# Attention pairs: probability transposes for the two unshared query tiles spread over four row groups and PSUM banks 1–4

A Trainium2 kernel in raw Bass, reviewed for correctness before it was run.

## The reference

~~~python
import jax, jax.numpy as jnp
from jax import lax
import numpy as np
D_MODEL = 1024
BATCH = 1
SEQ = 512
DEPTH = 2
CHUNK = 64
N_MIXERS = 2
GLA_HEADS = 4
GLA_DK = D_MODEL // 2
GLA_DV = D_MODEL
GLA_DK_HEAD = GLA_DK // GLA_HEADS
GLA_DV_HEAD = GLA_DV // GLA_HEADS
GLA_GATE_RANK = 16
GLA_GATE_TAU = 16.0
GLA_IN_WIDTH = 2 * GLA_DK + 2 * GLA_DV + GLA_GATE_RANK
ATT_HEADS = 16
ATT_HEAD_DIM = D_MODEL // ATT_HEADS
LEFT_CHUNKS = 8
BAND = (LEFT_CHUNKS + 1) * CHUNK
MAX_REL = 128
N_REL = 2 * MAX_REL + 1
D_FF = 4 * D_MODEL
DEEPNORM_ALPHA = (2.0 * DEPTH) ** 0.25
DEEPNORM_BETA = (8.0 * DEPTH) ** -0.25
LN_EPS = 1e-5
RMS_EPS = 1e-6
NEG_INF = -1e30
N_GLA_LAYERS = (DEPTH + 1) // 2
N_ATT_LAYERS = DEPTH // 2
def layer_norm(x, g, b):
    xf = x.astype(jnp.float32)
    mu = jnp.mean(xf, -1, keepdims=True)
    var = jnp.mean(jnp.square(xf - mu), -1, keepdims=True)
    return ((xf - mu) * lax.rsqrt(var + LN_EPS)).astype(x.dtype) * g + b
def gla_mixer(u, w_in, w_gk2, b_gk, g_norm, w_out):
    B_, S_, _ = u.shape
    nC = S_ // CHUNK
    proj = u @ w_in
    q, k, v, g, gk_lr = jnp.split(
        proj, [GLA_DK, 2 * GLA_DK, 2 * GLA_DK + GLA_DV, 2 * GLA_DK + 2 * GLA_DV], axis=-1)
    log_a = jax.nn.log_sigmoid((gk_lr @ w_gk2 + b_gk).astype(jnp.float32)) / GLA_GATE_TAU
    def to_chunks(t, hd):
        return t.reshape(B_, nC, CHUNK, GLA_HEADS, hd).transpose(0, 3, 1, 2, 4)
    qc = to_chunks(q.astype(jnp.float32), GLA_DK_HEAD) * (GLA_DK_HEAD ** -0.5)
    kc = to_chunks(k.astype(jnp.float32), GLA_DK_HEAD)
    vc = to_chunks(v.astype(jnp.float32), GLA_DV_HEAD)
    cum = jnp.cumsum(to_chunks(log_a, GLA_DK_HEAD), axis=3)
    e_pos = jnp.exp(cum)
    e_neg = jnp.exp(-cum)
    q_fwd = qc * e_pos
    a_fwd = jnp.einsum('bhntd,bhnsd->bhnts', q_fwd, kc * e_neg)
    a_bwd = jnp.einsum('bhntd,bhnsd->bhnts', qc * e_neg, kc * e_pos)
    lower = jnp.tril(jnp.ones((CHUNK, CHUNK), dtype=bool))
    o_intra = jnp.einsum('bhnts,bhnsv->bhntv', jnp.where(lower, a_fwd, a_bwd), vc)
    k_to_end = kc * jnp.exp(cum[:, :, :, -1:, :] - cum)
    chunk_decay = jnp.exp(cum[:, :, :, -1, :])
    def step(state, inp):
        qs, ke, vv, dec = inp
        o = jnp.einsum('bhtk,bhkv->bhtv', qs, state)
        state = state * dec[..., None] + jnp.einsum('bhtk,bhtv->bhkv', ke, vv)
        return state, o
    s0 = jnp.zeros((B_, GLA_HEADS, GLA_DK_HEAD, GLA_DV_HEAD), jnp.float32)
    _, o_inter = lax.scan(step, s0, (jnp.moveaxis(q_fwd, 2, 0), jnp.moveaxis(k_to_end, 2, 0),
                                     jnp.moveaxis(vc, 2, 0), jnp.moveaxis(chunk_decay, 2, 0)))
    o = o_intra + jnp.moveaxis(o_inter, 0, 2)
    o = o * lax.rsqrt(jnp.mean(jnp.square(o), -1, keepdims=True) + RMS_EPS)
    o = o * g_norm.astype(jnp.float32)[None, :, None, None, :]
    o = o.transpose(0, 2, 3, 1, 4).reshape(B_, S_, GLA_DV).astype(u.dtype)
    return (o * jax.nn.silu(g)) @ w_out
def chunk_attention(u, w_in, b_in, rel_bias, w_out):
    B_, S_, _ = u.shape
    nC = S_ // CHUNK
    q, k, v = jnp.split(u @ w_in + b_in, 3, axis=-1)
    def heads(t):
        return t.reshape(B_, S_, ATT_HEADS, ATT_HEAD_DIM).transpose(0, 2, 1, 3)
    pad = LEFT_CHUNKS * CHUNK
    qc = (heads(q) * (ATT_HEAD_DIM ** -0.5)).reshape(B_, ATT_HEADS, nC, CHUNK, ATT_HEAD_DIM)
    kp = jnp.pad(heads(k), ((0, 0), (0, 0), (pad, 0), (0, 0)))
    vp = jnp.pad(heads(v), ((0, 0), (0, 0), (pad, 0), (0, 0)))
    key_valid = jnp.arange(S_ + pad) >= pad
    rel = jnp.clip(pad + jnp.arange(CHUNK)[:, None] - jnp.arange(BAND)[None, :], -MAX_REL, MAX_REL) + MAX_REL
    bias = rel_bias.astype(jnp.float32)[:, rel]
    def one_chunk(inp):
        qi, start = inp
        kb = lax.dynamic_slice_in_dim(kp, start, BAND, axis=2)
        vb = lax.dynamic_slice_in_dim(vp, start, BAND, axis=2)
        mb = lax.dynamic_slice_in_dim(key_valid, start, BAND)
        s = jnp.einsum('bhtd,bhjd->bhtj', qi, kb).astype(jnp.float32) + bias
        p = jax.nn.softmax(jnp.where(mb, s, NEG_INF), axis=-1).astype(vb.dtype)
        return jnp.einsum('bhtj,bhjd->bhtd', p, vb)
    o = lax.map(one_chunk, (jnp.moveaxis(qc, 2, 0), jnp.arange(nC) * CHUNK))
    o = o.transpose(1, 0, 3, 2, 4).reshape(B_, S_, D_MODEL)
    return o @ w_out
def squared_relu_mlp(u, w1, w2):
    return jnp.square(jax.nn.relu(u @ w1)) @ w2
def first_inputs(seed: int = 0) -> dict:
    key = jax.random.key(seed)
    ks = jax.random.split(key, 16)
    nrm = lambda k, shape, s: jax.random.normal(k, shape, jnp.float32) * s
    D = D_MODEL
    return {
        "x": nrm(ks[0], (BATCH, SEQ, D), 1.0),
        "c": nrm(ks[1], (BATCH, D), 1.0),
        "w_ada": nrm(ks[2], (DEPTH, D, 6 * D), 0.1 * D ** -0.5),
        "b_ada": nrm(ks[3], (DEPTH, 6 * D), 0.02),
        "ln_g": 1.0 + nrm(ks[4], (DEPTH, 2, D), 0.02),
        "ln_b": nrm(ks[5], (DEPTH, 2, D), 0.02),
        "gla_w_in": nrm(ks[6], (N_GLA_LAYERS, D, GLA_IN_WIDTH), D ** -0.5),
        "gla_w_gk2": nrm(ks[7], (N_GLA_LAYERS, GLA_GATE_RANK, GLA_DK), GLA_GATE_RANK ** -0.5),
        "gla_b_gk": nrm(ks[8], (N_GLA_LAYERS, GLA_DK), 0.1),
        "gla_g_norm": 1.0 + nrm(ks[9], (N_GLA_LAYERS, GLA_HEADS, GLA_DV_HEAD), 0.02),
        "gla_w_out": nrm(ks[10], (N_GLA_LAYERS, GLA_DV, D), DEEPNORM_BETA * GLA_DV ** -0.5),
        "att_w_in": nrm(ks[11], (N_ATT_LAYERS, D, 3 * D), D ** -0.5),
        "att_b_in": nrm(ks[12], (N_ATT_LAYERS, 3 * D), 0.02),
        "att_rel_bias": nrm(ks[13], (N_ATT_LAYERS, ATT_HEADS, N_REL), 0.2),
        "att_w_out": nrm(ks[14], (N_ATT_LAYERS, D, D), DEEPNORM_BETA * D ** -0.5),
        "ff_w1": nrm(jax.random.fold_in(ks[15], 0), (DEPTH, D, D_FF), D ** -0.5),
        "ff_w2": nrm(jax.random.fold_in(ks[15], 1), (DEPTH, D_FF, D), DEEPNORM_BETA * D_FF ** -0.5),
    }
def first_block(x, c, w_ada, b_ada, ln_g, ln_b, gla_w_in, gla_w_gk2, gla_b_gk, gla_g_norm, gla_w_out,
              att_w_in, att_b_in, att_rel_bias, att_w_out, ff_w1, ff_w2):
    c_act = jax.nn.silu(c)
    for i in range(DEPTH):
        mods = jnp.split(c_act @ w_ada[i] + b_ada[i], 6, axis=-1)
        sh1, sc1, g1, sh2, sc2, g2 = [m[:, None, :] for m in mods]
        u = x * (1.0 + sc1) + sh1
        j = i // N_MIXERS
        if i % N_MIXERS == 0:
            y = gla_mixer(u, gla_w_in[j], gla_w_gk2[j], gla_b_gk[j], gla_g_norm[j], gla_w_out[j])
        else:
            y = chunk_attention(u, att_w_in[j], att_b_in[j], att_rel_bias[j], att_w_out[j])
        x = layer_norm(DEEPNORM_ALPHA * x + (1.0 + g1) * y, ln_g[i, 0], ln_b[i, 0])
        u = x * (1.0 + sc2) + sh2
        y = squared_relu_mlp(u, ff_w1[i], ff_w2[i])
        x = layer_norm(DEEPNORM_ALPHA * x + (1.0 + g2) * y, ln_g[i, 1], ln_b[i, 1])
    return x
HGRN_HEADS = 4
HGRN_KEY = 128
HGRN_VAL = 128
HGRN_KW = HGRN_HEADS * HGRN_KEY
HGRN_VW = HGRN_HEADS * HGRN_VAL
HGRN_CHUNK = 64
POOL_WINDOWS = (2, 4, 8, 16)
POOL_GROUP = 128
POOL_WIDTH = POOL_GROUP * len(POOL_WINDOWS)
FOX_HEADS = 16
FOX_HEAD_DIM = 64
FOX_WIDTH = FOX_HEADS * FOX_HEAD_DIM
FOX_BLOCK = 128
EVEN_IN = 2 * HGRN_KW + 2 * HGRN_VW + 2 * POOL_WIDTH
EVEN_MIX = HGRN_VW + POOL_WIDTH
ODD_IN = 4 * FOX_WIDTH + FOX_HEADS
N_EVEN = (DEPTH + 1) // 2
N_ODD = DEPTH // 2
EPS = 1e-6
def rms_norm(x, g):
    xf = x.astype(jnp.float32)
    y = xf * lax.rsqrt(jnp.mean(xf * xf, axis=-1, keepdims=True) + EPS)
    return (y * g.astype(jnp.float32)).astype(x.dtype)
def hgrn2_chunked(q, k, v, logf):
    b_, s_, h_, kd = q.shape
    vd = v.shape[-1]
    nc = s_ // HGRN_CHUNK
    def to_chunks(t):
        return t.reshape(b_, nc, HGRN_CHUNK, h_, t.shape[-1]).transpose(1, 0, 3, 2, 4)
    causal = jnp.tril(jnp.ones((HGRN_CHUNK, HGRN_CHUNK), dtype=bool))
    def step(state, inp):
        qc, kc, vc, gc = inp
        cum = jnp.cumsum(gc, axis=2)
        diff = cum[:, :, :, None, :] - cum[:, :, None, :, :]
        decay = jnp.where(causal[:, :, None], jnp.exp(jnp.minimum(diff, 0.0)), 0.0)
        scores = jnp.einsum('bhtk,bhsk,bhtsk->bhts', qc, kc, decay)
        out = (jnp.einsum('bhts,bhsv->bhtv', scores, vc)
               + jnp.einsum('bhtk,bhkv->bhtv', qc * jnp.exp(cum), state))
        last = cum[:, :, -1:, :]
        state = (jnp.exp(last[:, :, 0, :])[..., None] * state
                 + jnp.einsum('bhsk,bhsv->bhkv', kc * jnp.exp(last - cum), vc))
        return state, out
    s0 = jnp.zeros((b_, h_, kd, vd), jnp.float32)
    _, out = lax.scan(step, s0, (to_chunks(q), to_chunks(k), to_chunks(v), to_chunks(logf)))
    return out.transpose(1, 0, 3, 2, 4).reshape(b_, s_, h_, vd)
def multiscale_pool(u):
    b_, s_, _ = u.shape
    groups = u.reshape(b_, s_, len(POOL_WINDOWS), POOL_GROUP)
    csum = jnp.cumsum(groups, axis=1)
    csum = jnp.concatenate([jnp.zeros_like(csum[:, :1]), csum], axis=1)
    pos = jnp.arange(s_)
    outs = []
    for gi, w in enumerate(POOL_WINDOWS):
        cg = csum[:, :, gi]
        lagged = jnp.concatenate([jnp.zeros((b_, w - 1, POOL_GROUP), cg.dtype), cg[:, :s_ - w + 1]], axis=1)
        count = jnp.minimum(pos + 1, w).astype(cg.dtype)[None, :, None]
        outs.append((cg[:, 1:] - lagged) / count - groups[:, :, gi])
    return jnp.stack(outs, axis=2)
def even_mixer(h, w_in, lower, onorm_g, pool_w, pool_scale, w_out):
    b_, s_, _ = h.shape
    proj = (h @ w_in).astype(jnp.float32)
    cuts = [HGRN_KW, 2 * HGRN_KW, 2 * HGRN_KW + HGRN_VW, 2 * HGRN_KW + 2 * HGRN_VW,
            2 * HGRN_KW + 2 * HGRN_VW + POOL_WIDTH]
    q, f, i, g_a, u, g_b = jnp.split(proj, cuts, axis=-1)
    lb = lower.astype(jnp.float32)
    forget = lb + (1.0 - lb) * jax.nn.sigmoid(f)
    logf = jnp.log(forget)
    key = 1.0 - forget
    kh = lambda t: t.reshape(b_, s_, HGRN_HEADS, HGRN_KEY)
    o_a = hgrn2_chunked(kh(q), kh(key), i.reshape(b_, s_, HGRN_HEADS, HGRN_VAL), kh(logf))
    o_a = rms_norm(o_a, onorm_g.reshape(HGRN_HEADS, HGRN_VAL)).reshape(b_, s_, HGRN_VW) * jax.nn.silu(g_a)
    pooled = multiscale_pool(u)
    o_b = jnp.einsum('bsgc,gcd->bsgd', pooled, pool_w.astype(jnp.float32)).reshape(b_, s_, POOL_WIDTH)
    o_b = o_b * pool_scale.astype(jnp.float32) * jax.nn.silu(g_b)
    mixed = jnp.concatenate([o_a, o_b], axis=-1).astype(h.dtype)
    return mixed @ w_out
def odd_mixer(h, w_in, b_f, qnorm_g, knorm_g, w_out):
    b_, s_, _ = h.shape
    proj = (h @ w_in).astype(jnp.float32)
    q, k, v, g, fl = jnp.split(proj, [FOX_WIDTH, 2 * FOX_WIDTH, 3 * FOX_WIDTH, 4 * FOX_WIDTH], axis=-1)
    hd = lambda t: t.reshape(b_, s_, FOX_HEADS, FOX_HEAD_DIM)
    q = rms_norm(hd(q), qnorm_g).transpose(0, 2, 1, 3)
    k = rms_norm(hd(k), knorm_g).transpose(0, 2, 1, 3)
    v = hd(v).transpose(0, 2, 1, 3)
    logf = jax.nn.log_sigmoid(fl + b_f.astype(jnp.float32))
    cumf = jnp.cumsum(logf, axis=1).transpose(0, 2, 1)
    scale = FOX_HEAD_DIM ** -0.5
    outs = []
    for blk in range(s_ // FOX_BLOCK):
        q0 = blk * FOX_BLOCK
        q1 = q0 + FOX_BLOCK
        logits = (jnp.einsum('bhqd,bhkd->bhqk', q[:, :, q0:q1], k[:, :, :q1]) * scale
                  + cumf[:, :, q0:q1, None] - cumf[:, :, None, :q1])
        mask = jnp.arange(q0, q1)[:, None] >= jnp.arange(q1)[None, :]
        probs = jax.nn.softmax(jnp.where(mask, logits, -jnp.inf), axis=-1)
        outs.append(jnp.einsum('bhqk,bhkd->bhqd', probs, v[:, :, :q1]))
    o = jnp.concatenate(outs, axis=2).transpose(0, 2, 1, 3).reshape(b_, s_, FOX_WIDTH)
    o = o * jax.nn.silu(g)
    return o.astype(h.dtype) @ w_out
def second_inputs(seed: int = 0) -> dict:
    key = jax.random.key(seed)
    ks = jax.random.split(key, 16)
    nrm = jax.random.normal
    f32 = jnp.float32
    return {
        'x': nrm(ks[0], (BATCH, SEQ, D_MODEL), f32),
        'c': nrm(ks[1], (BATCH, D_MODEL), f32),
        'norm_g': 1.0 + 0.05 * nrm(ks[2], (DEPTH, D_MODEL), f32),
        'ada_w': 0.5 * D_MODEL ** -0.5 * nrm(ks[3], (DEPTH, D_MODEL, 3 * D_MODEL), f32),
        'ada_b': 0.02 * nrm(ks[4], (DEPTH, 3 * D_MODEL), f32),
        'hgrn_lb': 0.1 * nrm(ks[5], (DEPTH + 1, HGRN_KW), f32),
        'even_w_in': D_MODEL ** -0.5 * nrm(ks[6], (N_EVEN, D_MODEL, EVEN_IN), f32),
        'hgrn_onorm_g': 1.0 + 0.05 * nrm(ks[7], (N_EVEN, HGRN_VW), f32),
        'pool_w': POOL_GROUP ** -0.5 * nrm(ks[8], (N_EVEN, len(POOL_WINDOWS), POOL_GROUP, POOL_GROUP), f32),
        'pool_scale': 1.0 + 0.05 * nrm(ks[9], (N_EVEN, POOL_WIDTH), f32),
        'even_w_out': EVEN_MIX ** -0.5 * nrm(ks[10], (N_EVEN, EVEN_MIX, D_MODEL), f32),
        'odd_w_in': D_MODEL ** -0.5 * nrm(ks[11], (N_ODD, D_MODEL, ODD_IN), f32),
        'fox_b_f': jax.random.uniform(ks[12], (N_ODD, FOX_HEADS), f32, 1.0, 4.0),
        'fox_qnorm_g': 1.0 + 0.05 * nrm(ks[13], (N_ODD, FOX_HEAD_DIM), f32),
        'fox_knorm_g': 1.0 + 0.05 * nrm(ks[14], (N_ODD, FOX_HEAD_DIM), f32),
        'odd_w_out': FOX_WIDTH ** -0.5 * nrm(ks[15], (N_ODD, FOX_WIDTH, D_MODEL), f32),
    }
def second_block(x, c, norm_g, ada_w, ada_b, hgrn_lb, even_w_in, hgrn_onorm_g, pool_w, pool_scale,
              even_w_out, odd_w_in, fox_b_f, fox_qnorm_g, fox_knorm_g, odd_w_out):
    lower = jnp.cumsum(jax.nn.softmax(hgrn_lb.astype(jnp.float32), axis=0), axis=0)
    cond = jax.nn.silu(c)
    for l in range(DEPTH):
        mod = cond @ ada_w[l] + ada_b[l]
        shift, scale, gate = jnp.split(mod, 3, axis=-1)
        h = rms_norm(x, norm_g[l]) * (1.0 + scale[:, None, :]) + shift[:, None, :]
        j = l // 2
        if l % 2 == 0:
            y = even_mixer(h, even_w_in[j], lower[l], hgrn_onorm_g[j], pool_w[j], pool_scale[j], even_w_out[j])
        else:
            y = odd_mixer(h, odd_w_in[j], fox_b_f[j], fox_qnorm_g[j], fox_knorm_g[j], odd_w_out[j])
        x = x + gate[:, None, :] * y
    return x
def setup_inputs(seed=0):
    out = dict(first_inputs(seed))
    for name, value in second_inputs(seed + 1).items():
        if name != "x":
            out[name + "_2"] = value
    return out
def reference(
    x, c, w_ada, b_ada, ln_g, ln_b, gla_w_in, gla_w_gk2, gla_b_gk, gla_g_norm, gla_w_out,
    att_w_in, att_b_in, att_rel_bias, att_w_out, ff_w1, ff_w2, c_2, norm_g_2, ada_w_2, ada_b_2,
    hgrn_lb_2, even_w_in_2, hgrn_onorm_g_2, pool_w_2, pool_scale_2, even_w_out_2, odd_w_in_2,
    fox_b_f_2, fox_qnorm_g_2, fox_knorm_g_2, odd_w_out_2,
):
    x = first_block(
        x, c, w_ada, b_ada, ln_g, ln_b, gla_w_in, gla_w_gk2, gla_b_gk, gla_g_norm, gla_w_out,
        att_w_in, att_b_in, att_rel_bias, att_w_out, ff_w1, ff_w2,
    )
    return second_block(
        x, c_2, norm_g_2, ada_w_2, ada_b_2, hgrn_lb_2, even_w_in_2, hgrn_onorm_g_2, pool_w_2,
        pool_scale_2, even_w_out_2, odd_w_in_2, fox_b_f_2, fox_qnorm_g_2, fox_knorm_g_2,
        odd_w_out_2,
    )
_drawn_inputs = setup_inputs
def setup_inputs(seed=0):
    import zlib
    import numpy as np
    out = dict(_drawn_inputs(seed))
    spreads = {}
    factors = {'gla_b_gk': 6.422,
     'gla_g_norm': 8.0,
     'att_b_in': 7.44,
     'att_rel_bias': 7.17,
     'norm_g_2': 2.943,
     'ada_b_2': 2.992,
     'hgrn_lb_2': 7.488,
     'hgrn_onorm_g_2': 7.82,
     'pool_scale_2': 8.0,
     'fox_qnorm_g_2': 8.0,
     'fox_knorm_g_2': 8.0}
    for name, (base, spread) in spreads.items():
        noise = np.random.default_rng([zlib.crc32(name.encode()), seed]).standard_normal(out[name].shape)
        drawn = base * np.exp(spread * noise) if base else spread * noise
        out[name] = __import__('jax').numpy.asarray(drawn.astype(out[name].dtype))
    for name, factor in factors.items():
        out[name] = (out[name] * factor).astype(out[name].dtype)
    return out
~~~

## The kernel before

This version passed the check below.

Parts that the change does not touch are left out, as marked.

~~~python
from contextlib import ExitStack
import concourse.bass as bass
from concourse import mybir
F32 = mybir.dt.float32
F32R = mybir.dt.float32r
U32 = mybir.dt.uint32
ALU = mybir.AluOpType
ACT = mybir.ActivationFunctionType
AX = mybir.AxisListType.X
P = 128
SEQ = 512
D = 1024
ST = SEQ // P
KT = D // P
COLS = 512
HK = 4
FF = 4 * D
FB = FF // COLS
CH = 64
NC = SEQ // CH
DEPTH = 2
ALPHA = (2.0 * DEPTH) ** 0.25
LN_EPS = 1e-5
RMS_EPS = 1e-6
GLA_H, GLA_DK, GLA_DV, GLA_R, GLA_TAU = 4, 128, 256, 16, 16.0
HEADS, HD = 16, 64
POOLS = (2, 4, 8, 16)
LEVELS = (32, 16, 8, 4, 2, 1)
MAX_REL = 128
NEG = -1e30
RING0, RING = 4, 6
GATE1, GATE2, SHIFT1, SCALE1, SHIFT2, SCALE2 = (KT * i for i in range(6))
ROWS = {}
# ... lines 34 to 39 left out
NV = (_n + P - 1) // P
def build(nc, T, out):
    ctx = ExitStack()
    def sb(name, shape, dt=F32, where=None):
        return (where or ctx).enter_context(nc.sbuf_tensor(name, shape, dt))
    def sem(name):
        return ctx.enter_context(nc.semaphore(name))
    with ctx:
        banks = ctx.enter_context(nc.psum_tensor("bank", [P, 8, COLS], F32))
        bank = [banks[:, i, :] for i in range(8)]
        raw = sb("raw", [P, 2, HK, COLS])
        wsp = sb("wsp", [P, 2, 2, HK, COLS], F32R)
# ... lines 52 to 92 left out
        PANELS = [("gla_in", 6), ("gla_out", 2), ("ff0", None), ("att_in", 6), ("att_out", 2), ("ff1", None),
                  ("even_in", 6), ("even_out", 2), ("odd_in", 8), ("odd_out", 2)]
        PANELS_N = dict(PANELS)
# ... lines 96 to 99 left out
        W = {"gla_in": kview(T["gla_w_in"][0]), "gla_out": kview(T["gla_w_out"][0]),
# ... lines 101 to 117 left out
        SPLIT = ("hid_ff0", "in_att_in", "hid_ff1", "in_even_in", "in_odd_in")
# ... lines 119 to 132 left out
        FS = {}
# ... lines 134 to 173 left out
        WAVE = [(k, t) for w in range(HK) for k in range(HK) for t in range(ST) if max(k, t) == w]
        LAST_FIRST = ((0, 0), (1, 0), (2, 0), (0, 1), (1, 1), (2, 1), (3, 0), (3, 1))
# ... lines 176 to 262 left out
        def pe_first_row(pe):
            pe.wait_ge(cond_made, 3)
            for bk in (ROW_BANK, COPY_BANK):
                for k in range(KT):
                    mm = pe.matmul(banks[:, bk + k // ST, k % ST * P:k % ST * P + P],
                                   csil[:, k:k + 1].broadcast_to([P, P]), ident[:, :], start=True, stop=True)
                mm.then_inc(cond_made, 1)
        GLA_T = (0, 1, 4, 4, 5, 6, 7, 4)
# ... lines 271 to 316 left out
        GCOLS = SEQ // 2
        def group_at(g, k):
            return bank[ST + 2 * g + k // 2][:, k % 2 * GCOLS:k % 2 * GCOLS + GCOLS]
        NEED = {"hid_ff0": 2, "in_att_in": 1, "hid_ff1": 1, "in_even_in": 1, "in_odd_in": 1}
# ... lines 321 to 334 left out
        LAST_COLUMN = [(k, t) for k in (0, 1) for t in range(ST - 1)] + [(0, ST - 1), (1, ST - 1)] + [(k, t) for k in (2, 3) for t in range(ST)]
        TURN_AT = {"in_even_in": 2, "in_odd_in": 3}
# ... lines 337 to 406 left out
        U_READ = (None, None, None, None, 1, 2, 3, 4, 6, 8, 9, 10)
# ... lines 408 to 440 left out
        NORMED = {"hid_ff0": (1, 2), "in_att_in": (3, 4), "hid_ff1": (5, 6), "in_even_in": (10, 12), "in_odd_in": (13, 14)}
# ... lines 442 to 472 left out
        def sp_ff(sp, l):
            s, hid = FS[f"ff{l}"], TS[f"hid_ff{l}"]
            b = base[f"ff{l}"]
            def ada_tiles(m, blocks, peel=False):
                for k in blocks:
                    if not peel:
                        sp.wait_ge(s["ada_used"], RING * m + k - RING + 1)
# ... lines 480 to 518 left out
        def pe_ff(pe, l):
# ... lines 520 to 538 left out
            def down_tile(h, j, slot, t, bk, start=True, stop=True, high_first=False, span=(0, 3 * HK)):
                order = [(k, a, c) for k in range(HK) for a, c in PASSES]
                if high_first:
                    pe.wait_ge(hi_made, j + 1)
                    order = [(k, a, 0) for k in range(HK) for a in range(2)] + [(k, 0, 1) for k in range(HK)]
                for n, (k, a, c) in list(enumerate(order))[slice(*span)]:
                    if t == 0 and (c if high_first else n % 3 == 0):
                        low_ready(pe, j, k)
# ... lines 547 to 635 left out
        def dve_ff(dve, l, bias, one, gate, ln_at, before_pair, affine):
# ... lines 637 to 651 left out
            def add(i, n, peel=False):
                c = slice(n * COLS, n * COLS + COLS)
                for t in range(ST):
                    y = x[:, t, c]
# ... lines 656 to 665 left out
            def settle(n, t):
                c = slice(n * COLS, n * COLS + COLS)
                dchain(dve, dve.tensor_tensor(x[:, t, c], x[:, t, c], gate[:, c], ALU.mult))
                dchain(dve, dve.scalar_tensor_tensor(tok[:, t, c], tok[:, t, c], ALPHA, x[:, t, c], ALU.mult, ALU.add))
            def add_pair(n, t, settled=False):
                c, m = slice(n * COLS, n * COLS + COLS), ST * n + t
                if t < 3:
                    dve.wait_ge(s["ff2_tile"], 6 * (FB - 2) + 3 * n + t + 1)
# ... lines 674 to 736 left out
        def halves_of_last(t):
            return [slice(0, COLS), slice(COLS, D)] if t == ST - 1 else [slice(0, D)]
        def act_normalised(act, name, t, ready):
            act.wait_ge(var_made, norm0[name] + t + 1)
# ... lines 741 to 752 left out
        def dve_mix(dve, t, n, y, gate):
            c = slice(n * COLS, n * COLS + COLS)
            z = tok[:, t, c]
            dchain(dve, dve.tensor_tensor(y, y, gate[:, c], ALU.mult))
# ... lines 757 to 793 left out
        LOW_ROW = 32
# ... lines 795 to 809 left out
        GROUP = D // 4
        X_BANK, ROW_BANK, COPY_BANK = 4, 6, 1
# ... lines 812 to 923 left out
        cumd = nc.dram_tensor("cumd", (HEADS, SEQ), F32, kind="Internal").ap()
        rowd = nc.dram_tensor("rowd", (4, 16, P), F32, kind="Internal").ap()
# ... lines 926 to 935 left out
        RS = {n: {"x": sem(f"x_made_{n}")} for n in ("even_in", "odd_in")}
# ... lines 937 to 940 left out
        FIRST = [at + k for k in range(KT) for at in (SHIFT1, SCALE1)]
        AFTER = [*range(GATE1, SHIFT1), *range(SHIFT2, N0)]
        NCONST = 12 + max(POOLS) + 3 * len(LEVELS)
        PIECE = ((0, 0), (1, 0), (0, 1), (1, 1), (2, 0), (3, 0), (2, 1), (3, 1))
        GLA_S, GLA_D, GLA_O, GLA_KV = 0, 2, 4, 6
        GLA_PANEL = (0, 1, 2, 4, 3, 5)
# ... lines 947 to 953 left out
        def gla_pe(pe):
# ... lines 955 to 995 left out
            def scores(h):
                pe.wait_ge(s["qk"], 4 * h + 4)
                pe.wait_ge(s["keTs"], h + 1)
                for b, kk, qq in ((0, gkf[:, h % 2], gq[:, h]), (1, gkb[:, h % 2], gqb[:, h % 2])):
                    for n in range(NC):
                        cc = slice(n * CH, n * CH + CH)
                        mm = pe.matmul(bank[GLA_S + b][n % 2 * CH:n % 2 * CH + CH, cc], kk[:, cc], qq[:, cc], start=True, stop=True)
                mm.then_inc(s["a"], 1)
            def chunk_states(h, part):
# ... lines 1005 to 1012 left out
                for n in range(4 * part, min(4 * part + 4, NC - 1)):
                    pp = slice((n % 2) * CH, (n % 2) * CH + CH)
                    mm = pe.matmul(gla_kv(n), gke[pp, h % 2, n // 2 * P:n // 2 * P + P], gv[pp, n // 2, h * GLA_DV:h * GLA_DV + GLA_DV],
                                   start=True, stop=True)
                mm.then_inc(s["kv"], 1)
            def output(h):
# ... lines 1019 to 1025 left out
                for n in range(1, NC):
                    r = slice((n % 2) * CH, (n % 2) * CH + CH)
                    mm = pe.matmul(gla_o(h, n // 2)[r, :], gq[:, h, n * CH:n * CH + CH], gst[:, n, :], start=False,
                                   stop=True, skip_group_check=True)
# ... lines 1030 to 1100 left out
        def gla_act(act):
# ... lines 1102 to 1108 left out
            def evac(i):
# ... lines 1110 to 1112 left out
                wait_tile(act, "gla_in", seq, t)
                ps, c = bank[GLA_D + t % 2][:, :], slice((seq - 2) // 2 * COLS, (seq - 2) // 2 * COLS + COLS)
                if seq in (2, 4):
                    act.activation(gv[:, t, c], ps, ACT.Copy).then_inc(free, 1)
# ... lines 1117 to 1183 left out
        MODS_AT = (0, 0, 0, 0, 2, 1, 1, 0, 1, 1, 1, 0, 0, 1, 0, 0, 1, 1, 2, 1, 1, 1, 1, 1, 1, 1, 1, 1, 1, 0, 0, 0)
        def gla_dve(dve, modulation):
# ... lines 1186 to 1219 left out
            def taken(h):
# ... lines 1221 to 1223 left out
                for r in range(2):
                    pp = slice(r * CH, r * CH + CH)
                    fw = bank[GLA_S][pp, :].rearrange("p (c t) -> p c t", c=ST)[:, :, pp]
                    dchain(dve, dve.tensor_copy(gAT[pp, h % 2, :, pp], fw))
                for r in range(2):
                    pp = slice(r * CH, r * CH + CH)
                    bw = bank[GLA_S + 1][pp, :].rearrange("p (c t) -> p c t", c=ST)[:, :, pp]
                    m = gmask[pp, pp].bitcast(U32).unsqueeze(1).broadcast_to([CH, ST, CH])
# ... lines 1232 to 1244 left out
            def gate(n):
                t, c = n % ST, slice(n // ST * COLS, n // ST * COLS + COLS)
                dve.wait_ge(s["sg"], n + 1)
                dve.tensor_tensor(gg[:, t, c], gg[:, t, c], bank[GLA_D + t % 2][:, :], ALU.mult).then_inc(s["g"], 1)
            def written(h, tiles):
                dve.wait_ge(s["ss"], h + 1)
                hv_ = slice(h * GLA_DV, h * GLA_DV + GLA_DV)
                for c in tiles:
                    dve.wait_ge(s["g"], h // 2 * ST + c + 1)
# ... lines 1254 to 1272 left out
                if i == 15:
                    gate(3)
                for h, at in enumerate((8, 12, 24, 28)):
                    if i in (at, at + 1):
                        states(h, i - at)
                for h, at in enumerate((15, 19)):
                    if i == at:
                        written(h, range(ST))
                        if h:
                            dve.wait_ge(s["out"], 8)
                            dve.sem_inc(TS["mid_gla_out"]["tok_ready"], 1)
                if i == 30:
                    written(2, range(2))
                for h, at in enumerate((None, None, 4, 6)):
                    if i == at:
                        gates(h)
                for h, at in enumerate((None, None, 10, 14)):
                    if i == at:
                        to_end(h)
                if i == 14:
                    gate(2)
                for h, at in enumerate((0, 2, 11, 15)):
                    if i == at:
                        scaled(h)
                modulation(range(n, n + MODS_AT[i]))
                n += MODS_AT[i]
            written(2, range(2, 3))
            for k in range(2):
                dve_split_x(dve, "mid_gla_out", k)
            gate(7)
            written(2, range(3, 4))
            dve.wait_ge(s["out"], 3 * ST)
            dve.sem_inc(TS["mid_gla_out"]["tok_ready"], 1)
            dve_split_x(dve, "mid_gla_out", 2)
            written(3, range(ST))
            dve.wait_ge(s["out"], GLA_H * ST)
            dve.sem_inc(TS["mid_gla_out"]["tok_ready"], 1)
            for k in range(3, KT):
                dve_split_x(dve, "mid_gla_out", k)
        PAIRS = HEADS // 2
        NU = ST * PAIRS
        UNITS = [(p, qt) for p in range(PAIRS) for qt in (3, 1, 0, 2)]
        SHARED = (0, 2)
        D_BANK, O_BANK = 0, 7
        X_AT = (5, 0), (3, 0), (5, P), (1, 0)
        PR_AT = (0, 2 * P, 6 * P, 12 * P)
        def x_both(qt):
            b, c = X_AT[qt]
            return banks[:, b:b + 2, c:c + qt * P + P]
        def x_head(qt, j):
            return x_both(qt)[:, j]
        def pt_part(pt, qt):
            return {3: pt[:, 0:2 * SEQ], 1: pt[:, 4 * SEQ:5 * SEQ]}.get(qt, pt[:, 2 * SEQ:4 * SEQ])
        def pt_both(pt, qt):
            c = X_AT[qt][1]
            return pt_part(pt, qt).rearrange("p (j n) -> p j n", j=2)[:, :, c:c + qt * P + P]
        def pt_by_rows(pt, qt):
            return pt_part(pt, qt).rearrange("p (m r c) -> p r m c", r=2, c=HD)
        def x_turned(qt):
            b, n = X_AT[qt][0], SEQ // 2 if qt == 1 else SEQ
            return banks[:, b:b + 2, 0:n].rearrange("p r (m c) -> p r m c", c=HD)
        def x_block(qt, j, kt, r):
            return x_turned(qt)[:, r, j * (2 if qt == 1 else ST) + kt + (qt == 2)]
        def group_of(u):
            return u // 2 * 2 + 2 if UNITS[u][1] in SHARED else u + 1
        def pr_both(pr, qt):
            n = qt * P + P
            return pr[:, PR_AT[qt]:PR_AT[qt] + 2 * n].rearrange("p (j n) -> p j n", j=2)
        PASSES = ((0, 0), (0, 1), (1, 0))
        both = {n: sem("att_" + n) for n in ("s", "mx", "ex", "nm", "tr", "pt", "pv", "hi", "ol", "split")}
        bt_ld = [sem("bt_ld0"), sem("bt_ld1")]
        ct_ld, masked = sem("ct_ld"), sem("masked")
        a_sem = {"u0": 0, **both}
        f_sem = {n: sem("fox_" + n) for n in ("normed", "sq", "ms", "ln", "rs", "fl", "z", "zsum", "sp", "la", "cum", "lohi", "bf", "oh", "cw")}
        f_sem.update(both, u0=NU)
        def in_slots(halves):
            out, u, n, done = {}, 0, 0, 0
            for half, tiles in enumerate(halves):
                for i, (kind, at, cuts) in enumerate(tiles):
                    last = i == len(tiles) - 1
                    done += not last
                    for k0, k1 in zip((0, *cuts), (*cuts, KT)):
                        out[u] = (half, i, n, kind, at, k0, k1, last, done)
                        u += 1
                    n += 1
            return out
        TWO, THREE, FOUR = (4,), (3, 6), (2, 4, 6)
        def turned_tiles(p, *cuts):
            return [("T", (p, i), c) for i, c in enumerate(cuts)]
        VALUES = [("N", t, ()) for t in range(ST)]
        ATT_IN = in_slots([turned_tiles(4, TWO, FOUR), turned_tiles(5, TWO, FOUR), VALUES,
                           turned_tiles(6, TWO, TWO), turned_tiles(7, TWO, TWO), VALUES])
        ODD_IN = in_slots([turned_tiles(0, TWO, FOUR), turned_tiles(2, TWO, FOUR), VALUES,
                           turned_tiles(4, FOUR, TWO), VALUES, turned_tiles(6, FOUR, TWO)])
        def gate_number(p):
            return p if p < 4 else p + 4 if p < 6 else p + 8
        def wait_slot_tile(eng, name, piece):
            half, last, done = piece[0], piece[7], piece[8]
            if last:
                eng.wait_ge(w_used, base[name] + 2 * PHASE0[name] + half + 1)
            else:
                eng.wait_ge(tile_done, tile0[name] + 3 * PHASE0[name] + done)
        def pe_slot_piece(pe, name, ts, piece):
            half, i, number, kind, _, k0, k1, last, _ = piece
            if k0 == 0 and (kind == "T" or number % 2 == 0):
                pe.wait_ge(TS[ts]["bank_free"], KT + ST * PHASE0[name] + number)
            side = number % 2 * (COLS // 2)
            for k in range(k0, k1):
                if i == 0 and k % 2 == 0:
                    low_ready(pe, base[name] + 2 * PHASE0[name] + half, k // 2)
                for n, (a, b) in enumerate(PASSES):
                    start, stop = k == 0 and n == 0, k == KT - 1 and n == 2
                    w = by_columns(wsp[:, half % 2, b])[:, k]
                    if kind == "T":
                        mm = pe.matmul(bank[D_BANK][:, :], w[:, i * P:i * P + P], xT[:, a, k, :], start=start, stop=stop)
                    else:
                        mm = pe.matmul(bank[D_BANK][:, side:side + COLS // 2], xT[:, a, k, i * P:i * P + P], w, start=start, stop=stop)
            if k1 == KT:
                mm.then_inc(w_used if last else tile_done, 1)
        V_BANK = {"att_in": range(ST), "odd_in": (1, 2, 3, 0)}
        def pe_piece(pe, name, ts, seq, bk, kind, h, t, free, free_at, order=range(ST)):
            s = TS[ts]
            if h == 0:
                pe.wait_ge(free, free_at + order[t] + 1)
            for k in range(HK):
                if t == 0:
                    low_ready(pe, base[name] + 2 * seq + h, k)
                if seq == 0 and t == 0:
                    pe.wait_ge(s["xT_ready"], s["k0"] + HK * h + k + 1)
                mm = pe_tile(pe, bank[bk + order[t]][:, :], h, k, HK * h + k, t, kind, h == 0 and k == 0, h == 1 and k == HK - 1)
            if t == 3:
                mm.then_inc(w_used, 1)
            elif h == 1:
                mm.then_inc(tile_done, 1)
        def pe_out_piece(pe, s, name, n, t, h, first):
            j = base[name] + 2 * n
            for k in range(HK):
                kk = HK * h + k
                if first:
                    low_ready(pe, j + h, k)
                    if n == 0:
                        pe.wait_ge(s["ol"], s["u0"] // ST + kk + 1)
                for q, (a, b) in enumerate(PASSES):
                    mm = pe.matmul(bank[4 * n + t][:, :], (o_hi, o_lo)[a][name][:, kk, t * P:t * P + P], wsp[:, h, b, k, :],
                                   start=(kk == 0 and q == 0), stop=(kk == KT - 1 and q == 2))
            if t == 3:
                mm.then_inc(w_used, 1)
            elif h == 1:
                mm.then_inc(tile_done, 1)
        EARLY_OUT = {"att_out": (0, 1, 2), "odd_out": (1, 2, 0)}
        def pe_out(pe, s, name):
            for t, h in [(t, h) for h in range(2) for t in range(ST)][len(EARLY_OUT[name]):]:
                pe_out_piece(pe, s, name, 0, t, h, t == 0)
            for t, h in LAST_FIRST:
                if (t, h) == (ST - 1, 1) and name == "att_out":
                    pe_turned_group(pe, "hid_ff1", 0)
                pe_out_piece(pe, s, name, 1, t, h, t == 0)
        def dve_split(dve, hi, lo, src, done):
            dchain(dve, dve.tensor_copy(hi, src))
            dve.tensor_tensor(lo, src, hi.bitcast(F32), ALU.subtract).then_inc(done, 1)
        def dve_split_of(dve, s, ring, src, p):
            if p >= 2:
                dve.wait_ge(s["s"], s["u0"] + ST * (p - 1))
            dve_split(dve, ring[:, p % 2, 0], ring[:, p % 2, 1], src[:, p], s["split"])
        def pe_pairs(pe, s, name, out_name, ts, work, qr, kr, q32, k32, v, pr, pt, o_read, ahead=False):
            u0 = s["u0"]
            def scores(u):
                p, qt = UNITS[u]
                n = qt * P + P
                if u % ST == 0:
                    pe.wait_ge(s["split"], u0 // 2 + 2 * p + 2)
                if u < 2:
                    pe.wait_ge(TS[ts]["bank_free"], v_made + 2 + u)
                if u >= ST:
                    pe.wait_ge(s["pt"], u0 + group_of(u - ST))
                if qt == 0:
                    for j in range(2):
                        r = slice(j * HD, j * HD + HD)
                        mm = pe.matmul(x_head(qt, j), q32[r, p, 0:P], k32[r, p, 0:P], start=True, stop=True, skip_group_check=True)
                for i, (a, b) in enumerate(PASSES if qt else ()):
                    for j in range(2):
                        r = slice(j * HD, j * HD + HD)
                        mm = pe.matmul(x_head(qt, j), qr[r, p % 2, a, qt * P:qt * P + P], kr[r, p % 2, b, 0:n],
                                       start=(i == 0), stop=(i == 2), skip_group_check=True)
                mm.then_inc(s["s"], 1)
            v_made = KT + ST * (PHASE0[name] - 1)
            early = EARLY_OUT[out_name]
            def dense(u):
                if u in work:
                    pe_slot_piece(pe, name, ts, work[u])
            def out_ahead(t):
                if t:
                    pe.wait_ge(s["pt"], u0 + NU - ST + 1)
                else:
                    pe.wait_ge(TS[ts]["bank_free"], KT + ST * PHASE0[name] + 4 * ST)
                pe_out_piece(pe, s, out_name, 0, t, 0, t == early[0])
            def turned(w):
                qt = UNITS[w][1]
                pe.wait_ge(s["nm"], u0 + group_of(w))
                for j in range(2):
                    for kt in range(qt + 1):
                        for r, rows in enumerate((slice(0, HD), slice(HD, P))):
                            mm = pe.transpose(x_block(qt, j, kt, r), pr_both(pr, qt)[rows, j, kt * P:kt * P + P], ident[rows, rows])
                mm.then_inc(s["tr"], 1)
            def times_values(w):
                p, qt = UNITS[w]
                pe.wait_ge(s["pt"], u0 + w + 1)
                if w % ST == 0 and p:
                    pe.wait_ge(*o_read(p - 1))
                if p >= PAIRS // 2:
                    pe.wait_ge(TS[ts]["bank_free"], v_free(name, p, qt))
                for kt in range(qt + 1):
                    for j in range(2):
                        mm = pe.matmul(bank[O_BANK][j * HD:j * HD + HD, qt * P:qt * P + P],
                                       v[:, kt, (2 * p + j) * HD:(2 * p + j) * HD + HD], pt_both(pt, qt)[:, j, kt * P:kt * P + P],
                                       start=(kt == 0), stop=(kt == qt), skip_group_check=True)
                mm.then_inc(s["pv"], 1)
            for u in range(ST):
                scores(u)
            for u in range(0, NU, ST):
                dense(u)
                dense(u + 1)
                last = u + ST == NU
                if last and ahead:
                    out_ahead(0)
                quarters = u + 2 in work and work[u + 2][6] - work[u + 2][5] == KT // ST
                for w in range(u, u + ST):
                    if w == u + 3 and quarters:
                        dense(u + 2)
                    turned(w)
                if not quarters:
                    dense(u + 2)
                dense(u + 3)
                if last and ahead:
                    out_ahead(1)
                if not last:
                    for w in range(u + ST, u + 2 * ST):
                        scores(w)
                for w in range(u, u + ST):
                    times_values(w)
            for t in early[2:] if ahead else early:
                out_ahead(t)
        def v_free(name, p, qt):
            before = 4 if p < 6 else {"att_in": 12, "odd_in": 10}[name]
            return KT + ST * PHASE0[name] + before + qt + 1
        def act_pairs(act, s, name, ts, work, pr, pt, mx, sm, evac, load, out_high, high_first):
            u0 = s["u0"]
            def exponentials(u):
                head = pr_both(pr, UNITS[u][1])
                for j in range(2):
                    act.wait_ge(s["mx"], 2 * (u0 + u) + j + 1)
                    act.activation(head[:, j], head[:, j], ACT.Exp, scale=-1.0,
                                   bias=mx[:, 2 * u + j:2 * u + j + 1], accum_out=sm[:, 2 * u + j:2 * u + j + 1])\
                       .then_inc(s["ex"], 1)
            def tile_out(u):
                if u in work and work[u][6] == KT:
                    half, _, number, kind, at, _, _, last, _ = work[u]
                    if kind == "N" and number % 2 == 0:
                        return
                    wait_slot_tile(act, name, work[u])
                    evac(half, kind, at)
                    if last:
                        act_high(act, base[name] // 2 + PHASE0[name] + half // 2 + 1, half % 2)
            def copies(w):
                act.wait_ge(s["pv"], u0 + w)
                for n in range(2):
                    qt = UNITS[w + n][1]
                    act.wait_ge(s["tr"], u0 + w + n + 1)
                    act.activation(pt_by_rows(pt, qt), x_turned(qt), ACT.Copy).then_inc(s["pt"], 1)
                act.wait_ge(s["tr"], u0 + w + ST)
                act.activation(pt_by_rows(pt, 0), x_turned(0), ACT.Copy).then_inc(s["pt"], 2)
            for p in range(PAIRS + 1):
                u = ST * p
                for w in range(u, u + ST if p < PAIRS else u):
                    exponentials(w)
                if load and p + 2 < PAIRS:
                    load(act, p + 2)
                if p and high_first:
                    out_high(p - 1)
                tile_out(u)
                tile_out(u + 1)
                if p < PAIRS:
                    copies(u)
                if p and not high_first:
                    out_high(p - 1)
                tile_out(u + 2)
                tile_out(u + 3)
        def dve_pairs(dve, s, bias, pr, mx, sm, split_q, split_k, ready, between, gate, first, second):
            u0 = s["u0"]
            def largest(u):
                p, qt = UNITS[u]
                dve.wait_ge(s["s"], u0 + group_of(u))
                if u >= ST:
                    dve.wait_ge(s["tr"], u0 + u - ST + 1)
                for j in range(2):
                    dve.tensor_tensor_reduce(pr_both(pr, qt)[:, j], x_head(qt, j), bias(p, j, qt * P + P), -1.0, 3.0e38,
                                             ALU.add, ALU.min, mx[:, 2 * u + j:2 * u + j + 1]).then_inc(s["mx"], 1)
            def normalised(w):
                qt = UNITS[w][1]
                dve.wait_ge(s["ex"], 2 * (u0 + w + 1))
                rec = x_both(qt)[:, :, 0:1]
                dchain(dve, dve.reciprocal(rec, sm[:, 2 * w:2 * w + 2].unsqueeze(2)))
                both_heads = pr_both(pr, qt)
                dve.tensor_tensor(both_heads, both_heads, rec.broadcast_to([P, 2, qt * P + P]), ALU.mult).then_inc(s["nm"], 1)
            ready(0)
            for p in range(PAIRS + 1):
                u = ST * p
                if p < PAIRS:
                    for w in range(u, u + ST):
                        largest(w)
                    for w in range(u, u + ST):
                        normalised(w)
                        between(w)
                gate(u + 1)
                if p + 1 < PAIRS:
                    split_q(p + 1)
                    split_k(p + 1)
                if p:
                    first(p - 1)
                    second(p - 1)
                gate(u + 3)
                if p + 1 < PAIRS:
                    ready(p + 1)
        def att_bias_load(act, p):
# ... lines 1597 to 1605 left out
        def att_act(act):
# ... lines 1607 to 1609 left out
            def query(p, ps):
                return act.activation(aq[:, p], ps, ACT.Identity, scale=HD ** -0.5, bias=bq8[:, p:p + 1])
            def key(p, ps):
                return act.activation(ak[:, p], ps, ACT.Identity, bias=col("att_b_in", KT + p))
# ... lines 1614 to 1665 left out
        def fox_pe(pe):
            s = f_sem
            free = TS["in_odd_in"]["bank_free"]
            MS_AFTER = (1, 2, 4, 5)
# ... lines 1670 to 1696 left out
        def fox_act(act):
# ... lines 1698 to 1712 left out
            def root(i):
                act.wait_ge(s["ms"], i + 1)
                act.activation(u32[:, i % 2], bank[i // ST % 2 * 4 + i % ST][:, :], ACT.Ln, scale=1.0 / HD, bias=RMS_EPS)\
                   .then_inc(s["ln"], 1)
                act.wait_ge(s["ln"], i + 1)
# ... lines 1718 to 1769 left out
        def fox_dve(dve):
            s = f_sem
            free = TS["in_odd_in"]["bank_free"]
            dchain(dve, dve.tensor_scalar(qg8[:, :], col("fox_qnorm_g_2"), HD ** -0.5, None, ALU.mult))
            def square_low(i):
                dve.wait_ge(s["sq"], 2 * i + 2)
# ... lines 1776 to 1822 left out
        CT_AT = (0, P, 3 * P, 6 * P)
# ... lines 1824 to 1846 left out
        NL = len(LEVELS)
        ITEMS = [(h, 0) for h in range(4)] + [(h, lv) for h in range(4) for lv in (NL, *range(1, NL))]
        NI = len(ITEMS)
        LV, KE_BANK, KV_BANK, HD_BANK, HO_BANK = (0, 1), 2, 3, 5, 7
        EVEN_KIND = {2: "N", 3: "N", 4: "T", 5: "N"}
# ... lines 1852 to 1860 left out
        def hgrn_pe(pe):
# ... lines 1862 to 1882 left out
            def level(it):
# ... lines 1884 to 1894 left out
                for c in range(ST):
                    for r in range(2):
                        rows = slice(r * CH, r * CH + CH)
                        keys = kk[:, c * P + r * CH:c * P + r * CH + CH]
                        if lv == 0:
                            at = slice(c * P + r * CH, c * P + r * CH + CH)
                            o, q = bank[LV[it % 2]][rows, at], qq[:, at]
                        else:
                            at = slice(c * CH + r * CH // 2, c * CH + r * CH // 2 + CH // 2)
                            if j is None:
                                o, q = bank[LV[it % 2]][rows, at], qq[:, at]
                            else:
                                b = CH // LEVELS[lv - 1] // 2
                                o = bank[LV[it % 2]][rows, at].rearrange("p (n h) -> p n h", n=b)
                                q = qq[:, (2 * c + r) * b:(2 * c + r) * b + b, :]
                        mm = pe.matmul(o, keys, q, start=True, stop=True)
# ... lines 1911 to 1918 left out
            def chunk_states(h):
# ... lines 1920 to 1924 left out
                for n in range(NC - 1):
                    r = slice((n % 2) * CH, (n % 2) * CH + CH)
                    mm = pe.matmul(hgrn_kv(n), hkeT[r, h % 2, n // 2 * P:n // 2 * P + P], hv[r, n // 2, h * P:h * P + P],
                                   start=True, stop=True)
                mm.then_inc(s["kv"], 1)
            def output(h):
# ... lines 1931 to 1937 left out
                for n in range(1, NC):
                    r = slice((n % 2) * CH, (n % 2) * CH + CH)
                    mm = pe.matmul(bank[HO_BANK][r, n // 2 * P:n // 2 * P + P], hqe[:, h % 2, n * CH:n * CH + CH], hst[:, h % 2, n, :],
                                   start=False, stop=True, skip_group_check=True)
# ... lines 1942 to 2203 left out
        def _(sp):
            sp.dma_start(vrow[:, :, :], T["vec_rows"].rearrange("(t p) n -> p t n", p=P)).then_inc(vec_ld, 16)
            def x_columns(g):
                landed = (x_even_ld, x_odd_ld)[g % 2]
                if g >= 2:
                    sp.wait_ge(landed, 16)
                c = slice(g * GROUP, g * GROUP + GROUP)
                sp.dma_start(x[:, :, c], T["x"][0].rearrange("(s p) d -> p s d", p=P)[:, :, c]).then_inc(landed, 16)
            def first_weights(part):
# ... lines 2213 to 2306 left out
            for n in range(2):
                for t in range(ST):
                    sp.wait_ge(out_ready, ST * n + t + 1)
                    c = slice(n * COLS, n * COLS + COLS)
                    sp.dma_start(out[0, t * P:t * P + P, c], x[:, t, c]).then_inc(st_out, 16)
            sp.wait_ge(st_out, 32 + 32 * ST)
        @block.gpsimd
        def _(pool):
# ... lines 2315 to 2329 left out
            made(pool.affine_select(out=cmask[:, :], in_=cmask[:, :], compare_op=ALU.is_ge, fill=NEG, base=0,
                                    pattern=[[-1, P]], channel_multiplier=1))
            for n, r in enumerate((slice(0, HD), slice(HD, P))):
                pool.wait_ge(const_made, 9 + max(POOLS) + n)
                made(pool.memset(bones[r, r].bitcast(F32), 1.0))
# ... lines 2335 to 2396 left out
        LN_EXP = "natural_log_exp_and_others"
# ... lines 2398 to 2400 left out
        def _(act):
# ... lines 2402 to 2407 left out
            act.wait_ge(cond_made, 5)
            act.activation(crow[:, :], banks[:, COPY_BANK:COPY_BANK + 2, :].rearrange("p b n -> p (b n)"), ACT.Copy).then_inc(cond_made, 1)
            def second_weights():
                act_high(act, 0, 1, peel=True)
# ... lines 2412 to 2487 left out
        def _(dve):
# ... lines 2489 to 2494 left out
            for s, at in ((0, SHIFT1), (1, SCALE1)):
                dchain(dve, dve.tensor_scalar(first_bias[:, :, s], col("b_ada", at, KT).rearrange("p (g k) -> p g k", k=2), float(s), None,
                                              ALU.add))
            row = banks[:, ROW_BANK:ROW_BANK + 2, :].rearrange("p b n -> p (b n)")
            dve.wait_ge(cond_made, 4)
            for n in range(2 * KT):
# ... lines 2501 to 2542 left out
            last_tile_and_lows("hid_ff0", 2)
            dchain(dve, dve.tensor_scalar(bq8[:, :], col("att_b_in", 0, KT), HD ** -0.5, None, ALU.mult))
            def before_pair0():
                dve.wait_ge(FS["ff0"]["ada_used"], N0)
# ... lines 2547 to 2576 left out
            def gated(name, gate, new, halves):
                for n in range(2):
                    for t in range(ST):
                        c = slice(n * COLS, n * COLS + COLS)
                        wait_tile(dve, name, n, t)
                        y = bank[4 * n + t][:, :]
# ... lines 2583 to 2598 left out
_NAMES = ["x", "c", "b_ada", "ln_g", "ln_b", "gla_w_in", "gla_w_gk2", "gla_b_gk", "gla_g_norm", "gla_w_out",
# ... lines 2600 to 2602 left out
def kernel(**inputs):
# ... lines 2604 to 2610 left out
    inputs = dict(inputs, b_ada=np.asarray(inputs["b_ada"]).reshape(DEPTH, 6, D)[:, order],
                  ada_b_2=np.asarray(inputs["ada_b_2"]).reshape(6, D)[order])
    rows = []
    for name in ROWS:
        a = np.ascontiguousarray(inputs[name]).reshape(-1)
        if a.size < P:
            a = np.concatenate([a] * (P // a.size))
        rows.append(a.reshape(-1, P))
    rows = np.concatenate(rows)
    rows = np.concatenate([rows, np.zeros((NV * P - len(rows), P), rows.dtype)])
    rel = np.asarray(inputs["att_rel_bias"])[0]
    rel = rel[:, np.clip(SEQ - P + np.arange(P)[:, None] - np.arange(SEQ)[None, :], -MAX_REL, MAX_REL) + MAX_REL]
# ... lines 2623 to 2630 left out
    for name, a in [(n, inputs[n]) for n in _NAMES if n != "att_rel_bias"] + [("vec_rows", rows), ("rel_rows", rel), ("ada_rows", ada_rows), ("w16_rows", w16_rows)]:
        a = np.ascontiguousarray(a)
        arrays["in_" + name] = a
        aps[name] = nc.dram_tensor("in_" + name, a.shape, mybir.dt.from_np(a.dtype), kind="ExternalInput").ap()
    out = nc.dram_tensor("out_0", (1, SEQ, D), F32, kind="ExternalOutput").ap()
# ... lines 2636 to 2639 left out
~~~

## The change

The transposes of the softmax probabilities for query tiles 3 and 1 are cut into four 32-row pieces instead of two 64-row pieces, so that four row tiles of the PE array can run side by side. Each row group writes its own bank among 1–4, with tile 3 in columns 0–255 and tile 1 in columns 256–383. Tiles 0 and 2 keep their two-bank layout in banks 5 and 6. Because tiles 3 and 1 now share banks, the waits on `nm`, `tr` and `pt` move from single units to pairs of units.

~~~diff
--- before.py
+++ after.py
@@ -1325,13 +1325,17 @@
             return {3: pt[:, 0:2 * SEQ], 1: pt[:, 4 * SEQ:5 * SEQ]}.get(qt, pt[:, 2 * SEQ:4 * SEQ])
         def pt_both(pt, qt):
             c = X_AT[qt][1]
             return pt_part(pt, qt).rearrange("p (j n) -> p j n", j=2)[:, :, c:c + qt * P + P]
+        TURN_BANKS = {3: (1, 4, 0, 8), 1: (1, 4, 8, 4), 0: (5, 2, 0, 8), 2: (5, 2, 0, 8)}
+        def turn_rows(qt):
+            return P // TURN_BANKS[qt][1]
         def pt_by_rows(pt, qt):
-            return pt_part(pt, qt).rearrange("p (m r c) -> p r m c", r=2, c=HD)
+            return pt_part(pt, qt).rearrange("p (m r c) -> p r m c", r=TURN_BANKS[qt][1], c=turn_rows(qt))
         def x_turned(qt):
-            b, n = X_AT[qt][0], SEQ // 2 if qt == 1 else SEQ
-            return banks[:, b:b + 2, 0:n].rearrange("p r (m c) -> p r m c", c=HD)
+            b, n, at, blocks = TURN_BANKS[qt]
+            c = turn_rows(qt)
+            return banks[:, b:b + n, at * c:at * c + blocks * c].rearrange("p r (m c) -> p r m c", c=c)
         def x_block(qt, j, kt, r):
             return x_turned(qt)[:, r, j * (2 if qt == 1 else ST) + kt + (qt == 2)]
         def group_of(u):
             return u // 2 * 2 + 2 if UNITS[u][1] in SHARED else u + 1
@@ -1443,9 +1447,9 @@
                     pe.wait_ge(s["split"], u0 // 2 + 2 * p + 2)
                 if u < 2:
                     pe.wait_ge(TS[ts]["bank_free"], v_made + 2 + u)
                 if u >= ST:
-                    pe.wait_ge(s["pt"], u0 + group_of(u - ST))
+                    pe.wait_ge(s["pt"], u0 + (u - ST) // 2 * 2 + 2)
                 if qt == 0:
                     for j in range(2):
                         r = slice(j * HD, j * HD + HD)
                         mm = pe.matmul(x_head(qt, j), q32[r, p, 0:P], k32[r, p, 0:P], start=True, stop=True, skip_group_check=True)
@@ -1467,12 +1471,13 @@
                     pe.wait_ge(TS[ts]["bank_free"], KT + ST * PHASE0[name] + 4 * ST)
                 pe_out_piece(pe, s, out_name, 0, t, 0, t == early[0])
             def turned(w):
                 qt = UNITS[w][1]
-                pe.wait_ge(s["nm"], u0 + group_of(w))
+                pe.wait_ge(s["nm"], u0 + w // 2 * 2 + 2)
                 for j in range(2):
                     for kt in range(qt + 1):
-                        for r, rows in enumerate((slice(0, HD), slice(HD, P))):
+                        for r in range(TURN_BANKS[qt][1]):
+                            rows = slice(r * turn_rows(qt), r * turn_rows(qt) + turn_rows(qt))
                             mm = pe.transpose(x_block(qt, j, kt, r), pr_both(pr, qt)[rows, j, kt * P:kt * P + P], ident[rows, rows])
                 mm.then_inc(s["tr"], 1)
             def times_values(w):
                 p, qt = UNITS[w]
@@ -1536,9 +1541,9 @@
             def copies(w):
                 act.wait_ge(s["pv"], u0 + w)
                 for n in range(2):
                     qt = UNITS[w + n][1]
-                    act.wait_ge(s["tr"], u0 + w + n + 1)
+                    act.wait_ge(s["tr"], u0 + w + 2)
                     act.activation(pt_by_rows(pt, qt), x_turned(qt), ACT.Copy).then_inc(s["pt"], 1)
                 act.wait_ge(s["tr"], u0 + w + ST)
                 act.activation(pt_by_rows(pt, 0), x_turned(0), ACT.Copy).then_inc(s["pt"], 2)
             for p in range(PAIRS + 1):
~~~

## The check

The check is the build for the chip, then a run in the instruction-level simulator with its race detector on. The run must end, and the outputs must be finite and agree with the reference within bounds. The ways it can end:

A. it passes
B. a data race: two accesses to the same memory (SBUF, PSUM or DRAM) that nothing orders, a PSUM bank conflict among them
C. a semaphore race: a wait that different increments can meet, or an increment or clear that is not ordered with a wait and can change what the wait sees
D. deadlock or hang: instructions wait on each other for ever, whether the build finds the cycle, the simulator stops, or the run times out
E. NaN or inf turns up in an output or on the way
F. wrong values: finite, but they differ from the reference by more than the check allows
G. a read of memory that was never written or still holds another tile's data, or an access out of bounds
H. the build refuses the kernel: no space, an operand or instruction that the hardware rules do not allow, or a check of the builder such as low-precision accumulation
I. the chip stops the program with an error

## The review, before the run

**Layout.** `TURN_BANKS[3] = (1, 4, 0, 8)` gives `banks[:, 1:5, 0:256]` seen as [P, 4, 8, 32]. `TURN_BANKS[1] = (1, 4, 8, 4)` gives `banks[:, 1:5, 256:384]` as [P, 4, 4, 32]. `pt_by_rows` yields the same shapes from 1024 and 512 columns. Block index `j * 4 + kt` (or `j * 2 + kt`) followed by `r * 32 + c` matches what `pt_both` reads. Tiles 0 and 2 are unchanged. Safe.

**PE row tiles.** In the transposes of tiles 3 and 1, row group r always goes to bank 1 + r, so their different row tiles never share a bank. Rows start at 0, 32, 64 and 96. The Trainium skill's TensorE page lists all four as row tile positions. A builder objection to 96 is a small risk.

**DVE against `turned`.** Tile 3's transposes now overwrite banks 3 and 4, which hold tile 1's scores and its `rec` in column 0. The wait `u0 + w // 2 * 2 + 2` requires both units to be normalised first. `normalised(2)` and `normalised(3)` touch only banks 5 and 6. Safe.

**`copies` against `turned`.** Both copies wait for `tr >= u0 + w + 2`, so PE has finished banks 1–4 before ACT reads them. `turned(w+2)` and `turned(w+3)` write banks 5 and 6. Safe.

**Next group's scores.** Units 0 and 1 wait for `pt >= group + 2`, and units 2 and 3 for `+ 4`. The `pt` increments are 1, 1, 2 per group, so all four banks have been read before reuse. Safe.

**`pr` and `pt` reuse.** `largest` waits on `tr` of the unit four back, and `copies` waits on `pv`. Both are unchanged and still sufficient.

**Early output projection.** This is the other writer of banks 1 and 2 and deserves the least trust. `out_ahead(t)` calls `pe_out_piece(..., 0, t, 0, ...)`, which writes all 512 columns of `bank[4 * n + t]`, so t = 1 writes bank 1. Its guard is not in the diff: `pe.wait_ge(s["pt"], u0 + NU - ST + 1)`. In the old layout that was exact, because the first copy of the last group was the last reader of banks 1 and 2. Tile 1 was read from banks 3 and 4.

Now tile 1's copy also reads banks 1–4, columns 256–383. Take attention with u0 = 0 and NU = 32:
- ACT `copies(28)` waits for `tr >= 30`. It copies tile 3 and `pt` becomes 29. It then copies tile 1 from banks 1–4 and `pt` becomes 30.
- With `ahead`, PE runs `turned(28..31)` and then `out_ahead(1)` before any `times_values`. Slots 28–31 are not in `ATT_IN`, so `dense` adds no wait.
- `out_ahead(1)` passes at `pt >= 29`. Its piece has `first` false, so it has no further wait. Its first matmul with `start=True` overwrites bank 1, columns 256–383.

Nothing else puts the second copy before that write. `turned(30)` waits for `nm >= 32`, which depends on `ex`, and ACT issues those exponentials before `copies`. PE may therefore write bank 1 while, or before, ACT reads tile 1's transposes there. That is an unordered read and write in PSUM, and a bank conflict as well. The guard needed `+ 2`.

Without `ahead`, every `out_ahead` follows `times_values(31)`, which waits for `pt >= 32`, so that path is safe. The call sites are not shown. The unconditional `out_ahead(0)` fits only `EARLY_OUT["att_out"] = (0, 1, 2)`, so the attention call is the one that must pass `ahead`. `out_ahead(2)` there follows `times_values` and is safe.

**Semaphores and deadlock.** `nm`, `tr` and `pt` each have one incrementing engine. The pair waits only look back to work that does not depend on the waiter. No cycle.

**Numerics.** The transposes move the same values, so any wrong value would come from the race.

Chances: A 8%, B 81%, C 1%, D 1%, E 0.5%, F 3%, G 1%, H 4%, I 0.5%.

Forecast: B.

## The result

The version failed with a data race.

~~~text
PsumBankConflict: PSUM bank conflict (core 0): PE WRITE(bank) and the earlier Activation READ(bank) both use PSUM bank 1, partitions 0-31, and nothing orders them: the earlier instruction is Activation instruction #518 and engine PE is only synchronized with Activation instructions through #517. Two engines may not access one 2048-byte PSUM bank within the same 32-partition quadrant at the same time, reads included and whether or not their bytes overlap (here partitions 0-127 on Activation and 0-127 on PE): the bank is one single-ported RAM per partition and the hardware does not arbitrate. On trn2 the NEFF runs to completion and NRT reports TRAINIUM_NC_ERROR_TYPE_PSUM_COLLISION (NRT_EXEC_COMPLETED_WITH_ERR, code 1004), a colliding read can return corrupted data and a colliding Activation or DVE write is mostly dropped; measured for every pairing of a PE write, an Activation read or write and a DVE read or write in one block, clean across quadrants and across banks. Order the two with a semaphore wait, or put them on different banks. (neuron-cc's scheduler fences such pairs, in a pass concourse does not run; Tile serializes the accesses to each PSUM bank.)
Prior Instruction I-2054 : ACT Activation wait:S[att_tr]>=30 out=[dt.float32@aPT_set+2048:[[2560, 128], [32, 4], [128, 4], [1, 32]]] in=[dt.float32@bank_set+768:[[4096, 128], [512, 4], [1, 128]], 0, 1, 0] func=ActivationFunctionType.Copy  update:S[att_pt]++1
Current Instruction I-7382 :  PE Matmult wait:S[att_pt]>=29 out=[dt.float32@bank_set+512:[[4096, 128], [1, 512]]] in=[dt.float32r@wsp_set:[[8192, 128], [1, 512]], dt.float32r@att_o_hi_set+128:[[4096, 128], [1, 128]]] start_tensor_calc=True stop_tensor_calc=False tile_size=(128, 128) tile_position=(0, 0) 
~~~

## The repair

A later version passed the same check. Against the failing version:

~~~diff
--- before.py
+++ after.py
@@ -1460,19 +1460,19 @@
                                        start=(i == 0), stop=(i == 2), skip_group_check=True)
                 mm.then_inc(s["s"], 1)
             v_made = KT + ST * (PHASE0[name] - 1)
             early = EARLY_OUT[out_name]
             def dense(u):
                 if u in work:
                     pe_slot_piece(pe, name, ts, work[u])
             def out_ahead(t):
                 if t:
-                    pe.wait_ge(s["pt"], u0 + NU - ST + 1)
+                    pe.wait_ge(s["pt"], u0 + NU - ST + 2)
                 else:
                     pe.wait_ge(TS[ts]["bank_free"], KT + ST * PHASE0[name] + 4 * ST)
                 pe_out_piece(pe, s, out_name, 0, t, 0, t == early[0])
             def turned(w):
                 qt = UNITS[w][1]
                 pe.wait_ge(s["nm"], u0 + w // 2 * 2 + 2)
                 for j in range(2):
                     for kt in range(qt + 1):
                         for r in range(TURN_BANKS[qt][1]):
~~~

## Why

**The fault.** The change enlarged the set of reads of PSUM bank 1 and left one guard over that bank at its old count. Before it, `x_turned` took its banks from `X_AT`. Tile 3 was turned into banks 1 and 2, and tile 1 into banks 3 and 4. In each group of four units, tile 3's copy was then the only copy that read bank 1.

`TURN_BANKS = {3: (1, 4, 0, 8), 1: (1, 4, 8, 4), ...}` puts both tiles in banks 1 to 4. Tile 3 takes columns 0 to 255 and tile 1 takes columns 256 to 383. Bank 1 is now free only after both copies.

The wait in `scores` was raised to a pair of units. The wait in `out_ahead` was not: `pe.wait_ge(s["pt"], u0 + NU - ST + 1)`.

**The numbers.** The wait is `att_pt` ≥ 29, so `u0` is 0 and this is the attention call: 0 + 32 − 4 + 1 = 29. With `u0=NU` it would be 61.

In `copies(28)` both copies wait for `tr` ≥ 30. Tile 3's copy raises `pt` from 28 to 29, and tile 1's copy raises it to 30. The wait for 29 is therefore met while the second copy is still pending or running.

**The message.** The ACT instruction reads `bank_set+768`, which is bank 1 from column 256. It covers 128 columns in each of four banks, and this is tile 1. It writes at `aPT_set+2048`, the `4 * SEQ` of `pt_part`. The PE instruction writes all 512 columns from `bank_set+512`, which is bank 1. Its operand `att_o_hi_set+128` is block t = 1 at k = 0, so this is the first matmul of `out_ahead(1)`.

In PE code order, `out_ahead(1)` stands after `turned(28..31)` and before any `times_values` of that group, under `if last and ahead`. The wait for `pt` ≥ 32 in `times_values(31)` comes later. Slots 28 to 31 are not in `ATT_IN`, whose 28 slots are numbered 0 to 27, so `dense` adds no wait.

`first` is false for t = 1, so `low_ready` and the `ol` wait are not run. That agrees with PE being synchronised only "through #517", one instruction short of the reader.

**The repair.** Its one changed line makes the count `u0 + NU - ST + 2`, which is 30 here. In the code shown only ACT increments `pt`, and it does so in program order, so 30 is reached only when both copies have completed. This is a real ordering of the read before the write. It cures the race, and the passing run confirms it.

No deadlock follows. The two copies wait for `tr` ≥ 30, raised by `turned(28)` and `turned(29)`, and for `pv` ≥ 28 from earlier groups. All of these stand ahead of `out_ahead(1)` on PE.

The same line guards `out_ahead(2)`. On the attention path that call follows `times_values(31)`, so it was already ordered after the copies.

**Not settled.** The runs do not show how far apart in time the two accesses fall, or whether any value came out wrong, because the check stopped at the conflict.

## On a chip

Yes, it can do harm. The Trainium skill's PSUM page says an ACT read and a PE write in one bank and quadrant at the same time raise `PSUM_COLLISION`, with status 1004, and that the colliding reader mostly gets wrong data. By the code, a PE write that lands first would also replace columns 256 to 383 of bank 1 with projection sums before they are copied. How often the timing would bring this about is not shown.

## The review in hindsight

The review named the fault and chose the right letter. The deciding step was to ask who else writes banks 1 to 4 once two tiles share them. That led to `out_ahead`, which the diff leaves alone. The review then counted the guard against the copies: 29 after tile 3, 30 after tile 1.

It also closed the ways out one by one: no `dense` work in slots 28 to 31, `first` false, and `times_values(31)` coming too late. The tool reports this same pair of instructions, with PE waiting for `att_pt` at 29 and ACT for `att_tr` at 30.

One wording slip: it calls `out_ahead(0)` "unconditional", though the code has it under `if last and ahead`. What is fixed there is the tile number. The conclusion drawn from it, that attention is the call with `ahead`, holds.

## What to carry to other kernels

When a change moves data to other PSUM banks, list every writer and reader of each bank in the new layout, including code the diff does not touch. Recompute each wait that frees such a bank: a count that named the last reader before may name only the first of two now. Do this for whole banks by quadrant, since the PSUM rule holds whether or not the bytes overlap. Give special care to work issued early at the end of a loop, where the waits of the next trip no longer protect the bank.
